# MoE block pipeline: placement of the token gather and its evacuation across the tensor, scalar and vector streams, together with the waits after the last block and the final RMSNorm

A Trainium2 kernel in raw Bass, reviewed for correctness before it was run.

## The reference

~~~python
import math
import jax, jax.numpy as jnp
from jax import lax
import numpy as np
D_MODEL = 1024
BATCH = 1
SEQ = 256
DEPTH = 2
N_HEADS = 8
HEAD_DIM = 64
V_HEAD_DIM = 2 * HEAD_DIM
ATTN_QK_W = N_HEADS * 2 * HEAD_DIM
ATTN_V_W = N_HEADS * V_HEAD_DIM
Q_BLOCK = 128
CONV_W = 1024
CONV_K = 3
NUM_BUCKETS = 32
MAX_DISTANCE = 128
FF_DENSE = 2816
N_EXPERTS = 8
TOP_K = 2
FF_EXPERT = 3584
RMS_EPS = 1e-6
IN_W = 2 * ATTN_QK_W + ATTN_V_W + 3 * CONV_W + 2 * D_MODEL
N_DENSE_LAYERS = (DEPTH + 1) // 2
N_MOE_LAYERS = DEPTH // 2
kernel_name = "hybrid_diffattn_shortconv_moe_trunk"
def lambda_init_fn(layer_idx):
    return 0.8 - 0.6 * math.exp(-0.3 * layer_idx)
def rmsnorm(x, g):
    xf = x.astype(jnp.float32)
    y = xf * lax.rsqrt(jnp.mean(xf * xf, axis=-1, keepdims=True) + RMS_EPS)
    return (y * g.astype(jnp.float32)).astype(x.dtype)
def t5_causal_bucket(dist):
    max_exact = NUM_BUCKETS // 2
    is_small = dist < max_exact
    d = jnp.maximum(dist, 1).astype(jnp.float32)
    large = max_exact + (jnp.log(d / max_exact) / math.log(MAX_DISTANCE / max_exact)
                         * (NUM_BUCKETS - max_exact)).astype(jnp.int32)
    large = jnp.minimum(large, NUM_BUCKETS - 1)
    return jnp.where(is_small, dist, large)
def diff_attention(q, k, v, bias_dist, lam, lam_init, subln_g):
    B, S = q.shape[0], q.shape[1]
    nblk = S // Q_BLOCK
    scale = HEAD_DIM ** -0.5
    qb = q.reshape(B, nblk, Q_BLOCK, N_HEADS, 2, HEAD_DIM).swapaxes(0, 1)
    kf = k.astype(jnp.float32)
    vf = v.astype(jnp.float32)
    kpos = jnp.arange(S, dtype=jnp.int32)
    g = subln_g.astype(jnp.float32) * (1.0 - lam_init)
    def one_block(args):
        blk, qblk = args
        qpos = blk * Q_BLOCK + jnp.arange(Q_BLOCK, dtype=jnp.int32)
        dist = qpos[:, None] - kpos[None, :]
        bias = bias_dist[:, jnp.maximum(dist, 0)]
        s = jnp.einsum('bqhmd,bkhmd->bhmqk', qblk.astype(jnp.float32) * scale, kf)
        s = s + bias[None, :, None]
        s = jnp.where(dist >= 0, s, -jnp.inf)
        p = jax.nn.softmax(s, axis=-1)
        w = p[:, :, 0] - lam * p[:, :, 1]
        o = jnp.einsum('bhqk,bkhe->bqhe', w, vf)
        o = o * lax.rsqrt(jnp.mean(o * o, axis=-1, keepdims=True) + RMS_EPS) * g
        return o
    out = lax.map(one_block, (jnp.arange(nblk, dtype=jnp.int32), qb))
    return out.swapaxes(0, 1).reshape(B, S, ATTN_V_W).astype(q.dtype)
def short_gated_conv(h, gate_b, gate_c, conv_w):
    u = gate_c * h
    up = jnp.pad(u, ((0, 0), (CONV_K - 1, 0), (0, 0)))
    S = h.shape[1]
    y = conv_w[0] * up[:, 0:S] + conv_w[1] * up[:, 1:S + 1] + conv_w[2] * up[:, 2:S + 2]
    return gate_b * y
def swiglu(h, w_gu, w_down):
    gu = h @ w_gu
    g, u = jnp.split(gu, 2, axis=-1)
    return (jax.nn.silu(g) * u) @ w_down
def moe_swiglu(h, router_w, w_gu, w_down):
    B, S, D = h.shape
    xf = h.reshape(B * S, D)
    logits = (xf @ router_w).astype(jnp.float32)
    top_v, top_i = lax.top_k(logits, TOP_K)
    gates = jax.nn.softmax(top_v, axis=-1)
    cw = jnp.sum(jax.nn.one_hot(top_i, N_EXPERTS, dtype=jnp.float32) * gates[..., None], axis=1)
    cw = cw.astype(h.dtype)
    out = jnp.zeros_like(xf)
    for e in range(N_EXPERTS):
        out = out + cw[:, e:e + 1] * swiglu(xf, w_gu[e], w_down[e])
    return out.reshape(B, S, D)
def setup_inputs(seed: int = 0) -> dict:
    key = jax.random.key(seed)
    ks = jax.random.split(key, 17)
    f32 = jnp.float32
    nrm = lambda k, shape, s: (jax.random.normal(k, shape, f32) * s)
    x = jax.random.normal(ks[0], (BATCH, SEQ, D_MODEL), f32)
    rel_bias = nrm(ks[1], (NUM_BUCKETS, N_HEADS), 0.5)
    mix_norm_g = 1.0 + nrm(ks[2], (DEPTH, D_MODEL), 0.02)
    w_in = nrm(ks[3], (DEPTH, D_MODEL, IN_W), D_MODEL ** -0.5)
    lam_qk = nrm(ks[4], (DEPTH, 4, HEAD_DIM), 0.1)
    subln_g = 1.0 + nrm(ks[5], (DEPTH, V_HEAD_DIM), 0.02)
    conv_w = nrm(ks[6], (DEPTH, CONV_K, CONV_W), CONV_K ** -0.5)
    w_o_attn = nrm(ks[7], (DEPTH, ATTN_V_W, D_MODEL), ATTN_V_W ** -0.5)
    w_o_conv = nrm(ks[8], (DEPTH, CONV_W, D_MODEL), CONV_W ** -0.5)
    w_o = nrm(ks[9], (DEPTH, D_MODEL, D_MODEL), D_MODEL ** -0.5)
    ffn_norm_g = 1.0 + nrm(ks[10], (DEPTH, D_MODEL), 0.02)
    dense_w_gate_up = nrm(ks[11], (N_DENSE_LAYERS, D_MODEL, 2 * FF_DENSE), D_MODEL ** -0.5)
    dense_w_down = nrm(ks[12], (N_DENSE_LAYERS, FF_DENSE, D_MODEL), FF_DENSE ** -0.5)
    router_w = nrm(ks[13], (N_MOE_LAYERS, D_MODEL, N_EXPERTS), D_MODEL ** -0.5)
    expert_w_gate_up = nrm(ks[14], (N_MOE_LAYERS, N_EXPERTS, D_MODEL, 2 * FF_EXPERT), D_MODEL ** -0.5)
    expert_w_down = nrm(ks[15], (N_MOE_LAYERS, N_EXPERTS, FF_EXPERT, D_MODEL), FF_EXPERT ** -0.5)
    final_norm_g = 1.0 + nrm(ks[16], (D_MODEL,), 0.02)
    return {"x": x, "rel_bias": rel_bias, "mix_norm_g": mix_norm_g, "w_in": w_in,
            "lam_qk": lam_qk, "subln_g": subln_g, "conv_w": conv_w,
            "w_o_attn": w_o_attn, "w_o_conv": w_o_conv, "w_o": w_o,
            "ffn_norm_g": ffn_norm_g, "dense_w_gate_up": dense_w_gate_up,
            "dense_w_down": dense_w_down, "router_w": router_w,
            "expert_w_gate_up": expert_w_gate_up, "expert_w_down": expert_w_down,
            "final_norm_g": final_norm_g}
def reference(x, rel_bias, mix_norm_g, w_in, lam_qk, subln_g, conv_w, w_o_attn, w_o_conv, w_o,
              ffn_norm_g, dense_w_gate_up, dense_w_down, router_w, expert_w_gate_up,
              expert_w_down, final_norm_g):
    B, S, D = x.shape
    dists = jnp.arange(S, dtype=jnp.int32)
    bias_dist = rel_bias.astype(jnp.float32)[t5_causal_bucket(dists)].T
    offs = np.cumsum([ATTN_QK_W, ATTN_QK_W, ATTN_V_W, CONV_W, CONV_W, CONV_W, D_MODEL]).tolist()
    for l in range(DEPTH):
        h = rmsnorm(x, mix_norm_g[l])
        z = h @ w_in[l]
        q, k, v, ch, cb, cc, ga, gc = jnp.split(z, offs, axis=-1)
        q = q.reshape(B, S, N_HEADS, 2, HEAD_DIM)
        k = k.reshape(B, S, N_HEADS, 2, HEAD_DIM)
        v = v.reshape(B, S, N_HEADS, V_HEAD_DIM)
        lq = lam_qk[l].astype(jnp.float32)
        lam_init = lambda_init_fn(l)
        lam = jnp.exp(jnp.sum(lq[0] * lq[1])) - jnp.exp(jnp.sum(lq[2] * lq[3])) + lam_init
        a = diff_attention(q, k, v, bias_dist, lam, lam_init, subln_g[l])
        c = short_gated_conv(ch, cb, cc, conv_w[l])
        merged = jax.nn.sigmoid(ga) * (a @ w_o_attn[l]) + jax.nn.sigmoid(gc) * (c @ w_o_conv[l])
        x = x + merged @ w_o[l]
        h = rmsnorm(x, ffn_norm_g[l])
        if l % 2 == 0:
            f = swiglu(h, dense_w_gate_up[l // 2], dense_w_down[l // 2])
        else:
            f = moe_swiglu(h, router_w[l // 2], expert_w_gate_up[l // 2], expert_w_down[l // 2])
        x = x + f
    return rmsnorm(x, final_norm_g)
_drawn_inputs = setup_inputs
def setup_inputs(seed=0):
    import zlib
    import numpy as np
    out = dict(_drawn_inputs(seed))
    spreads = {}
    factors = {}
    for name, (base, spread) in spreads.items():
        noise = np.random.default_rng([zlib.crc32(name.encode()), seed]).standard_normal(out[name].shape)
        drawn = base * np.exp(spread * noise) if base else spread * noise
        out[name] = __import__('jax').numpy.asarray(drawn.astype(out[name].dtype))
    for name, factor in factors.items():
        out[name] = (out[name] * factor).astype(out[name].dtype)
    return out
~~~

## The kernel before

This version passed the check below.

Parts that the change does not touch are left out, as marked.

~~~python
import math
from contextlib import ExitStack
import concourse.bass as bass
from concourse import mybir
P = 128
F32 = mybir.dt.float32
F32R = mybir.dt.float32r
I32 = mybir.dt.int32
ALU = mybir.AluOpType
ACT = mybir.ActivationFunctionType
AX = mybir.AxisListType.X
D = 1024
SEQ = 256
TT = SEQ // P
KC = D // P
HEADS = 8
HD = 64
NBUCKETS = 32
EPS = 1e-6
DEPTH = 2
FF = 2816
FE = 3584
EXPERTS = 8
CHUNK = 512
HALF = 2048
RAW = 6
SPLIT = 3
FFW = 256
FSTEPS = FF // FFW
MSTEPS = FE // CHUNK
SLOTS = 3
COLS = EXPERTS + SLOTS + 1
LINE = 384
BIG = 1e30
MIX_HALVES = 44
DENSE_HALVES = 3 * FSTEPS
BLOCK_HALVES = 6 * MSTEPS
CYCLES = BLOCK_HALVES // RAW
# ... lines 39 to 41 left out
UNIT = [("q", 0), ("k", 0), ("v", 0), ("q", 1), ("k", 1), ("v", 1), ("ch", 0), ("cc", 0), ("cb", 0),
        ("ch", 1), ("cc", 1), ("cb", 1), ("ga", 0), ("ga", 1), ("gc", 0), ("gc", 1),
        ("conv", 0), ("conv", 1), ("attn", 0), ("attn", 1), ("wo", 0), ("wo", 1)]
UNITS = len(UNIT)
W_IN_COL = {"q": 0, "k": D, "v": 2 * D, "ch": 3 * D, "cb": 4 * D, "cc": 5 * D, "ga": 6 * D, "gc": 7 * D}
S_CONV, S_ATTN, S_WO = (2 * UNIT.index((kind, 0)) for kind in ("conv", "attn", "wo"))
# ... lines 48 to 66 left out
JOBS = mixer_jobs()
JOB_BANKS = {"scores": (4, 5), "turn_w": (6,), "values": (7,), "turn_a": (6,),
             "turn_qk": (4, 5), "turn_u": (4, 5), "turn_b": (4, 5), "turn_m": (6, 7)}
TURNS_OF_ROWS = ("turn_qk", "turn_u", "turn_b")
# ... lines 71 to 80 left out
BANK_AT, JOB_BEFORE, BANK_USES, LAST_JOB = count_bank_uses()
ROW_UNITS = [("q", 0), ("k", 0), ("q", 1), ("k", 1), ("cb", 0), ("cb", 1)]
ACT_ROWS = {(layer, u): 2 * (6 * layer + i + 1) for layer in range(DEPTH) for i, u in enumerate(ROW_UNITS)}
NORM_AT = {0: 0, 1: MIX_HALVES, 2: MIX0[1], 3: MOE0}
NORM_BANK = {0: 0, 1: 4, 2: 0, 3: 4}
X_ADDS = {1: 4, 2: 8, 3: 12}
def lambda_init(layer):
    return 0.8 - 0.6 * math.exp(-0.3 * layer)
def build(nc, x, rel_bias, mix_norm_g, w_in, lam_qk, subln_g, conv_w, w_o_attn, w_o_conv, w_o,
          ffn_norm_g, dense_gu, dense_down, router_w, expert_gu, expert_down, final_norm_g,
          bucket_of, out):
    lines = nc.dram_tensor("bias_lines", (HEADS, P, LINE), F32, kind="Internal").ap()
    with ExitStack() as ctx:
        def sb(name, shape, dt=F32):
            return ctx.enter_context(nc.sbuf_tensor(name, shape, dt))
        def sem(name):
            return ctx.enter_context(nc.semaphore(name))
# ... lines 98 to 100 left out
        X = sb("X", [P, TT, D])
# ... lines 102 to 133 left out
        recip = sb("recip", [P, 4])
        ssq = sb("ssq", [P, 2])
        nw = [sb(f"nw{i}", [P, 2]) for i in range(2)]
        nwi = sb("nwi", [P, 2], I32)
# ... lines 138 to 168 left out
        bank = [ctx.enter_context(nc.psum_tensor(f"bank{b}", [P, CHUNK], F32)) for b in range(8)]
# ... lines 170 to 175 left out
        def quad(ap):
            return ap.rearrange("p (c n) -> p c n", n=P)
        hrow, merged = tok_d(q_buf), tok_d(k_buf)
        qT, kT = k_tok(q_buf), k_tok(k_buf)
        v_rows, sig_conv = tok_d(v_buf), tok_d(k_buf)
        sig_attn = (tok_c(part), tok_c(rows))
        gain = yT[:, :]
        yTv = yT[:, :].rearrange("p (c t) -> p c t", t=SEQ)
        relb_bc = v_buf[0:64, 0:HEADS * P].rearrange("b (h p) -> b h p", p=P)
# ... lines 185 to 194 left out
        x_in = [sem(f"x_in{t}") for t in range(TT)]
        relb_in, bucket_in, lam_in, sub_in, conv_in, rtr_in, gain_in = (
            sem(n) for n in ("relb_in", "bucket_in", "lam_in", "sub_in", "conv_in", "rtr_in", "gain_in"))
        line_out, bias_in, out_sent = sem("line_out"), sem("bias_in"), sem("out_sent")
        landed = [sem(f"landed{i}") for i in range(RAW)]
# ... lines 200 to 210 left out
        x_new = sem("x_new")
        ss_ready, hrow_ready, norm_ps = sem("ss_ready"), sem("hrow_ready"), sem("norm_ps")
        hT_hi_ready, hT_lo_ready = sem("hT_hi_ready"), sem("hT_lo_ready")
        act_rows, dve_rows = sem("act_rows"), sem("dve_rows")
# ... lines 215 to 229 left out
        e_silu, e_rows, e_turn, e_hi, e_lo = sem("e_silu"), sem("e_rows"), sem("e_turn"), sem("e_hi"), sem("e_lo")
        y_hi_ready, y_lo_ready, scatter_ps, x_add = sem("y_hi_ready"), sem("y_lo_ready"), sem("scatter_ps"), sem("x_add")
        pick_r_ready, pick_ready = sem("pick_r_ready"), sem("pick_ready")
        spread_ps, spread_ready = sem("spread_ps"), sem("spread_ready")
        gather_ps, xg_act, xg_dve = sem("gather_ps"), sem("xg_act"), sem("xg_dve")
        col_ready, moe_step = sem("col_ready"), sem("moe_step")
        early_raw = {MOE0 + RAW // 2: v_buf[:, :],
                     MOE0 + RAW // 2 + 1: bias[:, :, :].rearrange("p h j -> p (h j)")[:, 0:HALF],
                     MOE0 + RAW // 2 + 2: k_buf[:, :]}
        def load_half(sp, n, src, cyc=0, slot_free=False):
            if n >= RAW and not slot_free:
                sp.wait_ge(lo_ready, n - RAW + 1 + RAW * cyc)
            dst = w_raw[:, n % RAW, :]
# ... lines 243 to 316 left out
        def _(sp):
            for t in range(TT):
                sp.dma_start(X[:, t, :], x[0, P * t:P * t + P, :]).then_inc(x_in[t], 16)
            sp.dma_start(gain, mix_norm_g[0].partition_broadcast(P)).then_inc(gain_in, 16)
            load_half(sp, 0, mixer_source(0, 0))
            load_half(sp, 1, mixer_source(0, 1))
# ... lines 323 to 348 left out
            for s in range(MIX_HALVES):
                load_half(sp, MIX0[1] + s, mixer_source(1, s))
            def stream_expert(e, b, opening=False):
                gu = expert_gu[0, e].rearrange("(k p) (two n) -> p k two n", p=P, two=2)
                down = expert_down[0, e].rearrange("(j p) n -> p j n", p=P)
# ... lines 354 to 362 left out
                for i in range(3):
                    load_half(sp, MOE0 + i, gate_up(i, 0), CYCLES * b)
                if opening:
                    job_in_bank(sp, 1, ("values", HEADS - 1), 7)
                    load_early(sp, MOE0 + 3, gate_up(3, 0))
# ... lines 368 to 387 left out
                for i in range(2):
                    load_half(sp, MOE0 + BLOCK_HALVES - 2 + i, down_rows(i, MSTEPS - 1), CYCLES * b)
            stream_expert(0, 0, opening=True)
            with sp.Fori(1, EXPERTS) as b:
                stream_expert(b, b)
            sp.wait_ge(route_ready, 1)
            blocks = sp.value_load(ctl_i[0:1, 0:1], min_val=EXPERTS, max_val=EXPERTS + SLOTS)
            with sp.If(blocks > EXPERTS):
                with sp.Fori(EXPERTS, blocks) as b:
                    e = sp.value_load(ctl_i[0:1, bass.ds(b - (EXPERTS - 1), 1)], min_val=0, max_val=EXPERTS - 1)
                    stream_expert(e, b)
            for t in range(TT):
                sp.wait_ge(hrow_ready, 2 * 4 + t + 1)
                sp.dma_start(out[0, P * t:P * t + P, :], hrow[:, t, :]).then_inc(out_sent, 16)
            sp.wait_ge(out_sent, 16 * TT)
        @block.gpsimd
        def _(pool):
# ... lines 405 to 458 left out
            for t in range(TT):
                pool.wait_ge(hr_hi_ready, t + 1)
                pool.tensor_tensor(hr_lo[:, t, :], hrow[:, t, :], hr_hi[:, t, :], ALU.subtract).then_inc(hr_lo_ready, 1)
            pool.wait_ge(places_out, 1)
            chain(pool.tensor_scalar(over[:, :], places[:, 2, :], float(P), None, ALU.is_gt))
# ... lines 464 to 491 left out
        def _(act):
# ... lines 493 to 506 left out
            def norm_sums(q, t):
                if q == 0:
                    act.wait_ge(x_in[t], 16)
                elif t == 0:
                    act.wait_ge(hrow_ready, 2 * q)
                if q:
                    act.wait_ge(x_new, X_ADDS[q] - 2 * (TT - 1 - t))
                if q or t:
                    act.wait_ge(ss_ready, 2 * q + t)
                act.activation(part[:, :], X[:, t, :], ACT.Square,
                               accum_out=ssq[:, t:t + 1]).then_inc(ss_ready, 1)
            def norm_hi(q, t):
                for g in range(2):
# ... lines 520 to 534 left out
            def next_gain(q, source):
                act.wait_ge(hrow_ready, 2 * q)
                act.wait_ge(cT_lo_ready, q + 1)
                act.dma_start(gain, source.partition_broadcast(P)).then_inc(gain_in, 16)
            def mixer(layer):
                n0 = MIX0[layer]
# ... lines 541 to 663 left out
                        split_hi(act, n + 3, it)
                        split_hi(act, n + 4, it)
                        act.wait_ge(half_used, n + 2 + RAW * it)
                        silu(m)
                turn_hi(FSTEPS - 1)
            def experts():
                act.wait_ge(hrow_ready, 8)
                for t in range(TT):
                    act.activation(hr_hi[:, t, :], hrow[:, t, :], ACT.Copy).then_inc(hr_hi_ready, 1)
                split_hi(act, MOE0 + 2)
                act.wait_ge(gap_ready, 1)
                act.activation(gap[:, :], gap[:, :], ACT.Exp).then_inc(gap_exp, 1)
                act.wait_ge(seats_ready, 1)
                act.activation(places[:, :, :].rearrange("p a e -> p (a e)"), bank[5][:, 0:3 * EXPERTS],
                               ACT.Copy).then_inc(places_out, 1)
                def gathered(g):
                    for i, b, dst in ((0, 6, xg_hi[:, 0:CHUNK]), (2, 3, xg_lo[:, 0:CHUNK])):
                        act.wait_ge(gather_ps, 4 * g + i + 1)
                        act.activation(dst, bank[b][:, :], ACT.Copy).then_inc(xg_act, 1)
                def take_y(b):
                    act.wait_ge(half_used, MOE0 + BLOCK_HALVES * b)
                    act.wait_ge(spread_ready, 2 * b)
                    for hf in range(2):
                        act.activation(y_hi[:, CHUNK * hf:CHUNK * (hf + 1)], bank[4 + hf][:, :], ACT.Copy,
                                       scale=gate[:, 0:1]).then_inc(y_hi_ready, 1)
                def silu(b, m):
                    act.wait_ge(e_rows, MSTEPS * b + m + 1)
                    act.activation(part[:, 0:CHUNK], bank[0][:, :], ACT.Silu).then_inc(e_silu, 1)
                def turn_hi(b, m):
                    act.wait_ge(e_turn, MSTEPS * b + m + 1)
                    act.activation(ffT_hi, bank[2][:, :], ACT.Copy).then_inc(e_hi, 1)
                def block(b, opening=False):
                    c = CYCLES * b
                    if not opening:
                        split_hi(act, MOE0, c)
                        split_hi(act, MOE0 + 1, c)
                        take_y(b)
                        split_hi(act, MOE0 + 2, c)
                    for i in range(3, 6):
                        split_hi(act, MOE0 + i, c, early=opening)
                    act.wait_ge(half_used, MOE0 + 4 + BLOCK_HALVES * b)
                    silu(b, 0)
                    act.wait_ge(spread_ps, b + 1)
                    act.activation(spread_r, bank[7][:, 0:SEQ].rearrange("p (t j) -> p t j", t=TT),
                                   ACT.Copy).then_inc(spread_ready, 1)
                    act.activation(gate[:, :], bank[7][:, SEQ:SEQ + 1], ACT.Copy).then_inc(spread_ready, 1)
                    with act.Fori(1, MSTEPS) as m:
                        cm = c + m - 1
                        split_hi(act, MOE0 + 6, cm)
                        turn_hi(b, m - 1)
                        for i in range(7, 11):
                            split_hi(act, MOE0 + i, cm)
                        act.wait_ge(half_used, MOE0 + 8 + RAW * cm)
                        silu(b, m)
                        split_hi(act, MOE0 + 11, cm)
                    turn_hi(b, MSTEPS - 1)
                    gathered(b + 1)
                act.wait_ge(moe_init, 1)
                gathered(0)
                block(0, opening=True)
                with act.Fori(1, EXPERTS) as b:
                    block(b)
                act.wait_ge(route_ready, 1)
                blocks = act.value_load(ctl_i[0:1, 0:1], min_val=EXPERTS, max_val=EXPERTS + SLOTS)
                with act.If(blocks > EXPERTS):
                    with act.Fori(EXPERTS, blocks) as b:
                        block(b)
                take_y(blocks)
                return blocks
            norm(0)
            mixer(0)
            norm(1)
            act.wait_ge(hrow_ready, 4)
            act.dma_start(gain, mix_norm_g[1].partition_broadcast(P)).then_inc(gain_in, 16)
            dense()
            norm(2)
            mixer(1)
            norm(3)
            act.wait_ge(hrow_ready, 8)
            act.dma_start(gain, final_norm_g.partition_broadcast(P)).then_inc(gain_in, 16)
            blocks = experts()
            act.wait_ge(e_rows, MSTEPS * EXPERTS)
            for t in range(TT):
                act.wait_ge(x_add, 4 * blocks + 2 * (t + 1))
                act.activation(part[:, :], X[:, t, :], ACT.Square, accum_out=ssq[:, t:t + 1]).then_inc(ss_ready, 1)
                act.wait_ge(ss_ready, 8 + t + 1)
        @block.vector
        def _(dve):
            count = [0]
            def chain(ins):
                count[0] += 1
                ins.then_inc(dve_step, 1)
                dve.wait_ge(dve_step, count[0])
            def rsqrt_of(sums, scale, t_):
                v, t, y = nw[0][:, t_], nw[1][:, t_], nwi[:, t_].bitcast(F32)
                chain(dve.tensor_scalar(v, sums, scale, EPS, ALU.mult, ALU.add))
# ... lines 760 to 765 left out
                return y
            def norm_rows(q, t):
                dve.wait_ge(ss_ready, 2 * q + t + 1)
                y = rsqrt_of(ssq[:, t:t + 1], 1.0 / D, slice(t, t + 1))
                dve.wait_ge(gain_in, 16 * (q + 1))
                dve.scalar_tensor_tensor(out=hrow[:, t, :], in0=X[:, t, :], scalar=y, in1=gain,
                                         op0=ALU.mult, op1=ALU.mult).then_inc(hrow_ready, 1)
            def add_sums(q, t):
                if t == 0:
# ... lines 775 to 777 left out
                for hf in range(2):
                    b = 4 + 2 * t + hf if q == 2 else 2 * hf + t
                    cols = slice(CHUNK * hf, CHUNK * (hf + 1))
                    dve.tensor_tensor(X[:, t, cols], X[:, t, cols], bank[b][:, :], ALU.add).then_inc(x_new, 1)
            def norm_lo(q, t):
# ... lines 783 to 788 left out
            def norm(q):
                if q:
                    add_sums(q, 0)
                norm_rows(q, 0)
                if q:
                    add_sums(q, 1)
                    norm_lo(q, 0)
                norm_rows(q, 1)
                if q == 0:
                    split_lo(dve, 0)
# ... lines 799 to 801 left out
            def mixer(layer):
                n0 = MIX0[layer]
                for s in range(MIX_HALVES + 1):
# ... lines 805 to 826 left out
                    for u in range(UNITS):
# ... lines 828 to 831 left out
                        if kind == "wo":
                            continue
                        cols = slice(CHUNK * i, CHUNK * (i + 1))
                        if kind in ("cc", "conv", "attn"):
                            dve.wait_ge(half_used, n0 + s)
# ... lines 837 to 985 left out
            def experts():
                for sm, n in ((e_rows, 1), (e_lo, 1), (y_hi_ready, 2), (scatter_ps, 4), (x_add, 4)):
                    dve.sem_inc(sm, n)
                dve.sem_inc(moe_init, 1)
                split_lo(dve, MOE0 + 2)
                route()
                def make_pick(g, rest_only=False):
                    dve.tensor_copy(seat[:, :], seats[:, :, bass.ds(g, 1)].rearrange("p c o -> p (c o)")).then_inc(col_ready, 1)
                    dve.wait_ge(col_ready, g + 1)
                    for t in range(TT):
                        dve.tensor_scalar(pick[:, t, :], iota_1[:, :], seat[:, t:t + 1], None,
                                          ALU.is_equal).then_inc(pick_ready, 1)
                        if not rest_only:
                            dve.tensor_scalar(pick_r[:, t, :], iota_1[:, :], seat[:, t:t + 1], None,
                                              ALU.is_equal).then_inc(pick_r_ready, 1)
                def gathered(g):
                    for i, b, dst in ((1, 7, xg_hi[:, CHUNK:D]), (3, 6, xg_lo[:, CHUNK:D])):
                        dve.wait_ge(gather_ps, 4 * g + i + 1)
                        dve.tensor_copy(dst, bank[b][:, :]).then_inc(xg_dve, 1)
                def take_y(b):
                    for hf in range(2):
                        dve.wait_ge(y_hi_ready, 2 * b + hf + 1)
                        dve.scalar_tensor_tensor(out=y_lo[:, CHUNK * hf:CHUNK * (hf + 1)], in0=bank[4 + hf][:, :],
                                                 scalar=gate[:, 0:1], in1=y_hi[:, CHUNK * hf:CHUNK * (hf + 1)],
                                                 op0=ALU.mult, op1=ALU.subtract).then_inc(y_lo_ready, 1)
                def add_scattered(b):
                    for i, bk in enumerate((6, 7, 3, 6)):
                        t, hf = i // 2, i % 2
                        dve.wait_ge(scatter_ps, 4 * b + i + 1)
                        dve.tensor_tensor(X[:, t, CHUNK * hf:CHUNK * (hf + 1)], X[:, t, CHUNK * hf:CHUNK * (hf + 1)],
                                          bank[bk][:, :], ALU.add).then_inc(x_add, 1)
                def gated(b, m):
                    dve.wait_ge(e_silu, MSTEPS * b + m + 1)
                    dve.wait_ge(e_lo, MSTEPS * b + m + 1)
                    dve.tensor_tensor(rows[:, 0:CHUNK], bank[1][:, :], part[:, 0:CHUNK], ALU.mult).then_inc(e_rows, 1)
                def turn_lo(b, m):
                    dve.wait_ge(e_hi, MSTEPS * b + m + 1)
                    dve.tensor_tensor(ffT_lo, bank[2][:, :], ffT_hi, ALU.subtract).then_inc(e_lo, 1)
                def block(b, opening=False):
                    c = CYCLES * b
                    if not opening:
                        split_lo(dve, MOE0, c)
                        split_lo(dve, MOE0 + 1, c)
                        take_y(b)
                        split_lo(dve, MOE0 + 2, c)
                    for i in range(3, 6):
                        split_lo(dve, MOE0 + i, c, early=opening)
                    gated(b, 0)
                    if not opening:
                        add_scattered(b)
                    dve.wait_ge(route_ready, 1)
                    dve.wait_ge(spread_ps, b + 1)
                    make_pick(b + 1)
                    with dve.Fori(1, MSTEPS) as m:
                        cm = c + m - 1
                        split_lo(dve, MOE0 + 6, cm)
                        turn_lo(b, m - 1)
                        for i in range(7, 11):
                            split_lo(dve, MOE0 + i, cm)
                        gated(b, m)
                        split_lo(dve, MOE0 + 11, cm)
                    turn_lo(b, MSTEPS - 1)
                    gathered(b + 1)
                make_pick(0, rest_only=True)
                gathered(0)
                block(0, opening=True)
                with dve.Fori(1, EXPERTS) as b:
                    block(b)
                blocks = dve.value_load(ctl_i[0:1, 0:1], min_val=EXPERTS, max_val=EXPERTS + SLOTS)
                with dve.If(blocks > EXPERTS):
                    with dve.Fori(EXPERTS, blocks) as b:
                        block(b)
                take_y(blocks)
                add_scattered(blocks)
            def constants():
                dve.wait_ge(lam_in, 16)
                for i in range(2):
                    chain(dve.tensor_tensor(lamq[:, :, 2 * i, :], lamq[:, :, 2 * i, :], lamq[:, :, 2 * i + 1, :], ALU.mult))
                    chain(dve.tensor_reduce(lam4[:, i, :], lamq[:, :, 2 * i, :], AX, ALU.add))
                dve.sem_inc(lam_sums, 1)
                dve.wait_ge(sub_in, 16)
                for l in range(DEPTH):
                    chain(dve.tensor_scalar(gsub[:, l, :], gsub[:, l, :], 1.0 - lambda_init(l), None, ALU.mult))
                dve.sem_inc(gsub_ready, 1)
            def lambdas():
                dve.wait_ge(lam_exp, 1)
                chain(dve.tensor_tensor(neg_lam[:, :], lam4[:, 1, :], lam4[:, 0, :], ALU.subtract))
                for l in range(DEPTH):
                    chain(dve.tensor_scalar(neg_lam[:, l:l + 1], neg_lam[:, l:l + 1], lambda_init(l), None, ALU.subtract))
            chain(dve.memset(zero_r[:, :].bitcast(F32), 0.0))
            chain(dve.memset(relb[NBUCKETS:64, :], -BIG))
            norm(0)
            dve.wait_ge(relb_in, 16)
            dve.tensor_copy(relb_bc, relb[:, :].unsqueeze(2).to_broadcast([64, HEADS, P])).then_inc(relb_ready, 1)
            mixer(0)
            norm(1)
            dve.sem_inc(d_rows, 1)
            dve.sem_inc(d_lo, 1)
            dense()
            norm(2)
            mixer(1)
            norm(3)
            experts()
            norm_rows(4, 0)
            norm_rows(4, 1)
        @block.tensor
        def _(pe):
            def bias_lines():
                n = DEPTH * 3 * KC
                pe.wait_ge(conv_in, 16)
                pe.transpose(bank[4][:, LINE:LINE + n], conv_rows[:, :], ident[0:n, 0:n]).then_inc(conv_ps, 1)
                pe.wait_ge(bucket_in, 16)
                pe.wait_ge(relb_ready, 1)
                for h in range(HEADS):
                    if h >= 4:
                        pe.wait_ge(line_sb, h - 3)
                    if h == 4:
                        pe.wait_ge(conv_sb, 1)
                    pe.matmul(bank[4 + h % 4][:, 0:LINE], relb_bc[0:NBUCKETS + 1, h, :], bucket,
                              start=True, stop=True).then_inc(line_ps, 1)
            def norm_turn(q, t):
                pe.wait_ge(hrow_ready, 2 * q + t + 1)
                for g in range(2):
                    for c in range(4):
                        k = 4 * g + c
                        ins = pe.transpose(bank[NORM_BANK[q] + 2 * t + g][:, P * c:P * c + P], hrow[:, t, P * k:P * k + P], ident[:, :])
                    ins.then_inc(norm_ps, 1)
            def mixer(layer):
                n0 = MIX0[layer]
                def half(s, tiles, chunks=range(4)):
                    u, hf = unit_of(s)
                    hi, lo = {"conv": (k_tok(cT_hi), k_tok(cT_lo)),
                              "attn": (k_tok(aT_hi), k_tok(aT_lo))}.get(UNIT[u][0], (k_tok(hT_hi), k_tok(hT_lo)))
                    pe.wait_ge(lo_ready, n0 + s + 1)
                    for t in tiles:
                        for c in chunks:
                            k = 4 * hf + c
                            whi, wlo = half_parts(n0 + s, 4, c)
                            ins = product(pe, bank[2 * (u % 2) + t][:, :], hi[:, k, P * t:P * t + P],
                                          lo[:, k, P * t:P * t + P], whi, wlo, k == 0, k == KC - 1)
                    return ins
                norm_turn(2 * layer, 0)
                for s in range(MIX_HALVES):
# ... lines 1129 to 1157 left out
                    for job in JOBS[s]:
# ... lines 1159 to 1186 left out
                        if kind == "scores":
                            pe.wait_ge(qk_ready, 8 * layer + (4 if i < 4 else 8))
                            for m in range(2):
                                r = slice(HD * m, HD * m + HD)
                                pe.matmul(bank[4 + m][:, 0:P], qT[r, i, 0:P], kT[r, i, 0:P], start=True, stop=True)
                                pe.matmul(bank[4 + m][:, P:LINE], qT[r, i, P:SEQ], kT[r, i, 0:SEQ],
# ... lines 1193 to 1198 left out
                        if kind == "values":
                            pe.wait_ge(wgtT_ready, head + 1)
                            pe.wait_ge(v_ready, 4 * layer + (2 if i < 4 else 4))
                            e = slice(P * i, P * i + P)
                            pe.matmul(bank[7][:, 0:P], wgtT[:, 0:P], v_rows[:, 0, e], start=True, stop=True)
                            pe.matmul(bank[7][:, P:2 * P], wgtT[:, P:2 * P], v_rows[:, 0, e], start=True, stop=False)
# ... lines 1205 to 1211 left out
            def dense():
# ... lines 1213 to 1247 left out
                def down(n, cyc, m, closing=False):
                    pe.wait_ge(lo_ready, n + 1 + RAW * cyc)
                    pe.wait_ge(d_lo, m + 2)
                    for t in range(TT):
                        for j in range(2):
                            whi, wlo = half_parts(n, 2, j)
                            at = slice(SEQ * j + P * t, SEQ * j + P * t + P)
                            for hf in range(2):
                                cols = slice(CHUNK * hf, CHUNK * (hf + 1))
                                ins = product(pe, bank[4 + 2 * t + hf][:, :], ffT_hi[:, at], ffT_lo[:, at],
                                              whi[:, cols], wlo[:, cols], False, False)
# ... lines 1259 to 1272 left out
            def experts():
                pe.wait_ge(rtr_lo_ready, 1)
                hi, lo = k_tok(hT_hi), k_tok(hT_lo)
                for t in range(TT):
                    norm_turn(3, t)
                    pe.wait_ge(hT_lo_ready, 12 + 2 * (t + 1))
                    for k in range(KC):
                        at = slice(P * t, P * t + P)
                        pe.matmul(bank[t][:, 0:2 * EXPERTS], hi[:, k, at],
                                  rtr_parts[:, k, :, :].rearrange("p a e -> p (a e)"),
# ... lines 1283 to 1287 left out
                pe.wait_ge(const_ready, 4)
                for dst, terms in ((slice(0, 8), ((before, 0),)), (slice(8, 16), ((ones, 0), (before, 1))),
                                   (slice(16, 24), ((ones, 0), (ones, 1)))):
                    for i, (left, t) in enumerate(terms):
                        ins = pe.matmul(bank[5][:, dst], left[:, :], mask[:, t, :], start=i == 0, stop=i == len(terms) - 1)
                ins.then_inc(place_ps, 1)
                def gather(g):
                    pe.wait_ge(pick_r_ready, 2 * g + 2)
                    for i, (src, k0, b) in enumerate(((hr_hi, 0, 6), (hr_hi, 4, 7), (hr_lo, 0, 3), (hr_lo, 4, 6))):
                        if i == 3:
                            pe.wait_ge(xg_act, 2 * g + 1)
                        for c in range(4):
                            for t in range(TT):
# ... lines 1301 to 1304 left out
                def up(n, cyc, b):
                    for hf in range(2):
                        pe.wait_ge(lo_ready, n + hf + 1 + RAW * cyc)
                        for c in range(4):
                            k = 4 * hf + c
                            whi, wlo = half_parts(n + hf, 4, c)
                            at = slice(P * k, P * k + P)
                            ins = product(pe, bank[b][:, :], xg_hi[:, at], xg_lo[:, at], whi, wlo, k == 0, k == KC - 1)
                        ins.then_inc(half_used, 1)
# ... lines 1314 to 1316 left out
                        ins = pe.transpose(bank[2][:, P * j:P * j + P], rows[:, P * j:P * j + P], ident[:, :])
                    ins.then_inc(e_turn, 1)
                def down(n, cyc, b, m):
                    pe.wait_ge(e_lo, MSTEPS * b + m + 2)
                    for i in range(2):
                        pe.wait_ge(lo_ready, n + i + 1 + RAW * cyc)
                        for j in range(2):
                            whi, wlo = half_parts(n + i, 2, j)
                            at = slice(P * (2 * i + j), P * (2 * i + j) + P)
                            for hf in range(2):
                                cols = slice(CHUNK * hf, CHUNK * (hf + 1))
                                ins = product(pe, bank[4 + hf][:, :], ffT_hi[:, at], ffT_lo[:, at],
                                              whi[:, cols], wlo[:, cols], False, False)
                        ins.then_inc(half_used, 1)
                def scatter(b, i):
                    t, hf = i // 2, i % 2
                    bk = (6, 7, 3, 6)[i]
                    if i == 3:
                        pe.wait_ge(x_add, 4 * b + 1)
                    cols = slice(CHUNK * hf, CHUNK * (hf + 1))
                    pe.matmul(bank[bk][:, :], spread_r[:, t, :], y_hi[:, cols], start=True, stop=False)
                    pe.matmul(bank[bk][:, :], spread_r[:, t, :], y_lo[:, cols], start=False,
                              stop=True).then_inc(scatter_ps, 1)
                def spread(b, opening):
                    if not opening:
                        pe.wait_ge(x_add, 4 * b + 2)
                    pe.wait_ge(pick_ready, 2 * b + 2)
                    for t in range(TT):
                        pe.transpose(bank[7][:, P * t:P * t + P], pick[:, t, :], ident[:, :])
                    for t in range(TT):
                        ins = pe.matmul(bank[7][:, SEQ:SEQ + 1], pick[:, t, :], seat[:, TT + t:TT + t + 1],
                                        start=t == 0, stop=t == TT - 1)
                    ins.then_inc(spread_ps, 1)
                pe.wait_ge(hr_lo_ready, 2)
                pe.wait_ge(moe_init, 1)
                def block(b, opening=False):
                    c = CYCLES * b
                    pe.wait_ge(xg_act, 2 * b + 2)
                    pe.wait_ge(xg_dve, 2 * b + 2)
                    up(MOE0, c, 0)
                    up(MOE0 + 2, c, 1)
                    if opening:
                        pe.wait_ge(places_out, 1)
                    else:
                        pe.wait_ge(y_lo_ready, 2 * b)
                    for hf in range(2):
                        pe.matmul(bank[4 + hf][:, :], zero_r[:, 0:P], zero_r[:, :], start=True, stop=False,
                                  skip_group_check=True)
                    if not opening:
                        for i in range(3):
                            scatter(b, i)
                    turn(b, 0)
                    if not opening:
                        scatter(b, 3)
                    spread(b, opening)
                    with pe.Fori(1, MSTEPS) as m:
                        cm = c + m - 1
                        up(MOE0 + 4, cm, 0)
                        up(MOE0 + 6, cm, 1)
                        down(MOE0 + 8, cm, b, m - 1)
                        turn(b, m)
                    pe.wait_ge(spread_ready, 2 * b + 2)
                    if not opening:
                        pe.wait_ge(x_add, 4 * b + 4)
                    gather(b + 1)
                    down(MOE0 + BLOCK_HALVES - 2, c, b, MSTEPS - 1)
                gather(0)
                block(0, opening=True)
                with pe.Fori(1, EXPERTS) as b:
                    block(b)
                pe.wait_ge(route_ready, 1)
                blocks = pe.value_load(ctl_i[0:1, 0:1], min_val=EXPERTS, max_val=EXPERTS + SLOTS)
                with pe.If(blocks > EXPERTS):
                    with pe.Fori(EXPERTS, blocks) as b:
                        block(b)
                pe.wait_ge(y_lo_ready, 2 * blocks)
                pe.wait_ge(xg_act, 2 * blocks + 2)
                pe.wait_ge(xg_dve, 2 * blocks + 2)
                for i in range(4):
                    scatter(blocks, i)
            pe.wait_ge(const_ready, 4)
            mixer(0)
            dense()
            mixer(1)
            experts()
def bucket_lines():
    import numpy as np
    dist = SEQ - 1 - np.arange(LINE)
    exact = NBUCKETS // 2
    d = np.maximum(dist, 1).astype(np.float32)
    large = exact + (np.log(d / np.float32(exact)) / np.float32(math.log(128 / exact))
                     * np.float32(NBUCKETS - exact)).astype(np.int32)
    bucket = np.where(dist < exact, dist, np.minimum(large, NBUCKETS - 1))
    bucket = np.where(dist < 0, NBUCKETS, bucket)
    return (np.arange(NBUCKETS + 1)[:, None] == bucket[None, :]).astype(np.float32)
_INS = ["x", "rel_bias", "mix_norm_g", "w_in", "lam_qk", "subln_g", "conv_w", "w_o_attn", "w_o_conv", "w_o",
        "ffn_norm_g", "dense_w_gate_up", "dense_w_down", "router_w", "expert_w_gate_up", "expert_w_down",
        "final_norm_g"]
def kernel(**inputs):
    import numpy as np
    import concourse.bacc as bacc
    from concourse.bass_utils import run_bass_kernel_spmd as run
    nc = bacc.Bacc("TRN2", target_bir_lowering=False, num_devices=1, dynamic_dma_scratch_size=1024)
    arrays, args = {}, []
    for name in _INS:
        arrays[f"in_{name}"] = np.ascontiguousarray(inputs[name])
        args.append(nc.dram_tensor(f"in_{name}", arrays[f"in_{name}"].shape, F32, kind="ExternalInput").ap())
    arrays["bucket_of"] = bucket_lines()
    args.append(nc.dram_tensor("bucket_of", arrays["bucket_of"].shape, F32, kind="ExternalInput").ap())
    out = nc.dram_tensor("out", (1, SEQ, D), F32, kind="ExternalOutput").ap()
    build(nc, *args, out)
    return run(nc, [arrays], core_ids=[0]).results[0]["out"]
~~~

## The change

Each expert block now gathers its own tokens at its start, instead of the previous block gathering them ahead of its closing down-projection. This removes the separate `gather(0)` prologue and the unused gather for a block past the last one. PE then drains banks 6, 7 and 3 with direct waits on `spread_ready` and `x_add` before the final scatter. The final norm computes both token tiles' inverse roots in one two-column `rsqrt_of` call, which halves that chain of small vector instructions.

~~~diff
--- before.py
+++ after.py
@@ -697,8 +697,10 @@
                     if not opening:
                         split_hi(act, MOE0, c)
                         split_hi(act, MOE0 + 1, c)
                         take_y(b)
+                    gathered(b)
+                    if not opening:
                         split_hi(act, MOE0 + 2, c)
                     for i in range(3, 6):
                         split_hi(act, MOE0 + i, c, early=opening)
                     act.wait_ge(half_used, MOE0 + 4 + BLOCK_HALVES * b)
@@ -716,11 +718,9 @@
                         act.wait_ge(half_used, MOE0 + 8 + RAW * cm)
                         silu(b, m)
                         split_hi(act, MOE0 + 11, cm)
                     turn_hi(b, MSTEPS - 1)
-                    gathered(b + 1)
                 act.wait_ge(moe_init, 1)
-                gathered(0)
                 block(0, opening=True)
                 with act.Fori(1, EXPERTS) as b:
                     block(b)
                 act.wait_ge(route_ready, 1)
@@ -1026,8 +1026,10 @@
                     if not opening:
                         split_lo(dve, MOE0, c)
                         split_lo(dve, MOE0 + 1, c)
                         take_y(b)
+                    gathered(b)
+                    if not opening:
                         split_lo(dve, MOE0 + 2, c)
                     for i in range(3, 6):
                         split_lo(dve, MOE0 + i, c, early=opening)
                     gated(b, 0)
@@ -1044,11 +1046,9 @@
                             split_lo(dve, MOE0 + i, cm)
                         gated(b, m)
                         split_lo(dve, MOE0 + 11, cm)
                     turn_lo(b, MSTEPS - 1)
-                    gathered(b + 1)
                 make_pick(0, rest_only=True)
-                gathered(0)
                 block(0, opening=True)
                 with dve.Fori(1, EXPERTS) as b:
                     block(b)
                 blocks = dve.value_load(ctl_i[0:1, 0:1], min_val=EXPERTS, max_val=EXPERTS + SLOTS)
@@ -1085,10 +1085,14 @@
             norm(2)
             mixer(1)
             norm(3)
             experts()
-            norm_rows(4, 0)
-            norm_rows(4, 1)
+            dve.wait_ge(ss_ready, 2 * 4 + TT)
+            y = rsqrt_of(ssq[:, 0:TT], 1.0 / D, slice(0, TT))
+            dve.wait_ge(gain_in, 16 * 5)
+            for t in range(TT):
+                dve.scalar_tensor_tensor(out=hrow[:, t, :], in0=X[:, t, :], scalar=y[:, t:t + 1], in1=gain,
+                                         op0=ALU.mult, op1=ALU.mult).then_inc(hrow_ready, 1)
         @block.tensor
         def _(pe):
             def bias_lines():
                 n = DEPTH * 3 * KC
@@ -1350,8 +1354,12 @@
                 pe.wait_ge(hr_lo_ready, 2)
                 pe.wait_ge(moe_init, 1)
                 def block(b, opening=False):
                     c = CYCLES * b
+                    if not opening:
+                        pe.wait_ge(spread_ready, 2 * b)
+                        pe.wait_ge(x_add, 4 * b)
+                    gather(b)
                     pe.wait_ge(xg_act, 2 * b + 2)
                     pe.wait_ge(xg_dve, 2 * b + 2)
                     up(MOE0, c, 0)
                     up(MOE0 + 2, c, 1)
@@ -1374,14 +1382,9 @@
                         up(MOE0 + 4, cm, 0)
                         up(MOE0 + 6, cm, 1)
                         down(MOE0 + 8, cm, b, m - 1)
                         turn(b, m)
-                    pe.wait_ge(spread_ready, 2 * b + 2)
-                    if not opening:
-                        pe.wait_ge(x_add, 4 * b + 4)
-                    gather(b + 1)
                     down(MOE0 + BLOCK_HALVES - 2, c, b, MSTEPS - 1)
-                gather(0)
                 block(0, opening=True)
                 with pe.Fori(1, EXPERTS) as b:
                     block(b)
                 pe.wait_ge(route_ready, 1)
@@ -1389,10 +1392,10 @@
                 with pe.If(blocks > EXPERTS):
                     with pe.Fori(EXPERTS, blocks) as b:
                         block(b)
                 pe.wait_ge(y_lo_ready, 2 * blocks)
-                pe.wait_ge(xg_act, 2 * blocks + 2)
-                pe.wait_ge(xg_dve, 2 * blocks + 2)
+                pe.wait_ge(spread_ready, 2 * blocks)
+                pe.wait_ge(x_add, 4 * blocks)
                 for i in range(4):
                     scatter(blocks, i)
             pe.wait_ge(const_ready, 4)
             mixer(0)
~~~

## The check

The check is the build for the chip, then a run in the instruction-level simulator with its race detector on. The run must end, and the outputs must be finite and agree with the reference within bounds. The ways it can end:

A. it passes
B. a data race: two accesses to the same memory (SBUF, PSUM or DRAM) that nothing orders, a PSUM bank conflict among them
C. a semaphore race: a wait that different increments can meet, or an increment or clear that is not ordered with a wait and can change what the wait sees
D. deadlock or hang: instructions wait on each other for ever, whether the build finds the cycle, the simulator stops, or the run times out
E. NaN or inf turns up in an output or on the way
F. wrong values: finite, but they differ from the reference by more than the check allows
G. a read of memory that was never written or still holds another tile's data, or an access out of bounds
H. the build refuses the kernel: no space, an operand or instruction that the hardware rules do not allow, or a check of the builder such as low-precision accumulation
I. the chip stops the program with an error

## The review, before the run

**Gather banks 6, 7, 3, 6.** PE writes them in `gather(b)`; ACT and DVE evacuate them in `gathered(b)`.
- The previous readers are the adds of `add_scattered(b-1)` and ACT's reads of bank 7 for `spread_r` and `gate`.
- `x_add` is seeded with 4 and gains 4 per non-opening block, so it stands at 4b when block b opens. `pe.wait_ge(x_add, 4 * b)` therefore covers all four adds, and at b=1 the seed meets it.
- ACT adds two to `spread_ready` per block, so `pe.wait_ge(spread_ready, 2 * b)` covers bank 7.
- The bank 6 reuse inside the gather waits for `xg_act >= 2b+1`, which is ACT's first copy of this gather.
- `scatter(b, ·)` and `spread(b)` write these banks only after `xg_act` and `xg_dve` reach 2b+2.

**`xg_hi`, `xg_lo`.** The copies wait on `gather_ps` at 4b+i+1. PE issues `gather(b)` after every `up` of block b-1, so the old contents have been read. One gather and one evacuation per block keep the counts exact: 4, 2 and 2.

**`pick_r`, `pick`, `seat`.** DVE rewrites them in `make_pick(b + 1)` after `spread_ps >= b+1`. `gather(b)` now sits in block b, but PE still issues it before `spread(b)`, so that wait still covers its reads. `gather(b)` needs `pick_r_ready >= 2b+2`, supplied in block b-1. The last `make_pick(blocks)` has no reader, and its column is at most 11 of `COLS` = 12.

**Deadlock.** This is the place of least trust, because ACT and DVE now reach `gathered(b)` only after two splits and `take_y(b)`.
- ACT's `take_y` needs `half_used >= MOE0 + 42b`. The closing `down` of block b-1 supplies it, and PE now issues that before `gather(b)`.
- That `down` needs `e_lo >= 7b+1`. The seed of 1 plus seven `turn_lo` calls per block gives exactly that, before DVE leaves block b-1.
- With three split slots, halves 42 and 43 of the stream need halves 39 and 40 used. Both precede the gather on PE.
- Half 44 needs half 41. It is split after `gathered(b)`, and only `up(MOE0 + 2)` wants it.
- PE's mid-gather wait needs only ACT's first copy. No cycle is left.
- The old order already let half 43 depend on a `down` issued after the gather. Split reuse therefore cannot have rested on the moved `gathered` call.

**Banks 4 and 5.** The closing `down` finishes before `take_y`, and the zeroing matmuls still wait for `y_lo_ready >= 2b`. The gather touches neither bank.

**Opening block.** All three engines run `gathered(0)` or `gather(0)` in the same relative position as before, after `moe_init` and, on PE, after `hr_lo_ready`.

**Tail.** No gather is outstanding, so dropping the `xg_*` waits is right.
- `spread_ready >= 2*blocks` orders `spread_r` and bank 7.
- `x_add >= 4*blocks` orders banks 3 and 6.
- `y_lo_ready >= 2*blocks` orders `y_lo`, and `y_hi` through DVE's wait on `y_hi_ready`.
- `scatter_ps` ends at 4*blocks+4, as `add_scattered(blocks)` expects.

These hold for 8 to 11 blocks, whether or not the `If` is taken.

**Final norm.**
- `ss_ready` is 8 after four norms and 10 after ACT's two Squares, so `2 * 4 + TT` waits for both columns of `ssq`.
- ACT's second Square waits for `x_add >= 4*blocks+4`, so there is no cycle with DVE, which has already issued its adds.
- `nw` and `nwi` are [P, 2] and the helper takes a slice. `y[:, t:t + 1]` is a valid [P, 1] scalar.
- Every step of the helper shown is chained with a semaphore, so `y` is complete before use.
- `gain_in` at 80 is the fifth load. `hrow_ready` reaches 9 and 10, as the output DMAs expect.
- The hidden middle of `rsqrt_of` could use a per-partition scalar that breaks at width 2. Its slice parameter and the tile width argue against that.

**Numerics.** The operations per column are unchanged. Nothing new is read before it is written.

A 91%, B 3%, C 1%, D 2%, E 0.5%, F 1%, G 0.5%, H 1%, I 0%.

Forecast: A

## The result

The version passed the check.

## Which parts matter

Each of these was run through the same check:

- the change without its part at lines 1089 to 1090 (from `norm_rows(4, 0)`) of the kernel before: passed the check
- the change without its part at lines 1354 to 1354 (from `pe.wait_ge(xg_act, 2 * b + 2)`) of the kernel before: deadlocked ("DeadlockException: Deadlock detected! / simulate(): machine quiescent with 12 timeline(s) still parked — deadlock: /   core 0 I-2311: parked on SemWait { wait: SyncWait { sync_type: semaphore, id: 207, ant_name: Some("gather_ps"), wait_mode: sem_ge_imm, wait_value: Some(1), wait_reg: None }, receive_overhead_ns: 8 }")
- the change without its part at lines 1378 to 1394 (from `pe.wait_ge(spread_ready, 2 * b + 2)`) of the kernel before: failed with a data race ("PsumBankConflict: PSUM bank conflict (core 0): DVE READ(bank6) and the earlier PE WRITE(bank6) both use PSUM bank 6, partitions 0-31, and nothing orders them: the earlier instruction is PE instruction #3977 and engine DVE is only synchronized with PE instructions through #3974. Two engines may not access one 2048-byte PSUM bank within the same 32-partition quadrant at the same time, reads included and whether or not their bytes overlap (here partitions 0-127 on PE and 0-127 on DVE): the bank is one single-ported RAM per partition and the hardware does no")

## Why

**One gather for one evacuation.** The evidence is clearest here. `gather` is PE's producer and `gathered` on ACT and DVE is its consumer. After the change each runs once per block, with the same b.

Two runs remove one half of the PE move.
- Without the part at line 1354, PE has no gather left, because `gather(0)` and `gather(b + 1)` are also gone. ACT, in code order, enters `block(0, opening=True)` and reaches `gathered(0)`, whose first wait is `gather_ps` at 4·0+0+1 = 1. PE enters its own block 0 and first meets `pe.wait_ge(xg_act, 2 * b + 2)`, which only ACT's copies can raise. The report shows a parked wait on `gather_ps` with value 1. DVE's first value is 2, so that wait is ACT's.
- Without the part at lines 1378 to 1394, every block is gathered twice, and the run ended in a bank 6 conflict between a PE write and a DVE read. A plausible reading is that a repeated gather writes bank 6 again before DVE's copy of the fourth group. The report does not say which DVE instruction it was, since `add_scattered` also reads bank 6.

**Banks 6, 7 and 3 at the block's start.** Block b-1 leaves `x_add` at 4b (seed 4, plus 4 for each non-opening block) and `spread_ready` at 2b. PE waits for exactly these before `gather(b)`.

By program order on each engine, the order may also be carried a second way. In block b-1, `turn_lo` follows `add_scattered` on DVE and `turn_hi` follows the `spread_r` and `gate` copies on ACT. PE's `down` waits for `e_lo`, which depends on both. No run drops these two waits alone, so whether either is needed is not settled.

**The longer path to `gathered(b)`.** ACT and DVE first split two halves and run `take_y(b)`. What they need from PE comes from the last `down` calls of block b-1 (half 39 in the loop's last trip, halves 40 and 41 in the closing one), all of which PE now issues before `gather(b)`. The closing `down` waits for `e_lo` at 7b+1, which the seed and seven `turn_lo` calls per block supply before DVE leaves block b-1.

A small slip would have closed a cycle: placing `gathered(b)` after `for i in range(3, 6)`. With `SPLIT = 3`, half 45 of the stream takes the slot of half 42. That half is used by `up(MOE0, c, 0)`, and in code order this stands behind `pe.wait_ge(xg_act, 2 * b + 2)`. Not run, and inferred in part, since the body of `split_hi` is left out.

**The tail.** ACT and DVE now raise `xg_act` and `xg_dve` to 2·blocks in all. Keeping the old wait for `2 * blocks + 2` after removing the spare gather could never be met. Not run by itself: the run that restored the old tail restored the old gathers too.

**Final norm.** `2 * 4 + TT` is 10, so both columns of `ssq` are written before the two-column `rsqrt_of`. The full version passed, and so did the version with the two `norm_rows(4, …)` calls, so both forms pass this check. Waiting only for 9 would let DVE read column 1 too early. Not run.

**Not settled.** No run shows whether the inputs took the branch `blocks > EXPERTS`. For 9 to 11 blocks the argument rests on counting alone.

## On a chip

The Trainium skill (PSUM — Partial Sum Buffer) says that a bank collision on the chip raises an error and can return wrong data, so the ordering of banks 6, 7 and 3 must also hold for block counts this run may not have reached; for those it rests on the counts in the code. Whether the new order is faster on a chip rests on nothing shown.

## The review in hindsight

The forecast was right. The step that the runs bear on most directly is "One gather and one evacuation per block keep the counts exact: 4, 2 and 2": the two failing runs broke exactly that balance, once with no gather and once with two.

The deadlock paragraph also did its work by ordering the closing `down` before `gather(b)` and checking `e_lo` at 7b+1.

The step on banks 6, 7 and 3 was right: the `x_add` and `spread_ready` waits cover the earlier reads. It does not mention that the `e_lo` increments PE waits for in block b-1 come, in program order, after the same DVE adds and ACT copies, so these waits may be redundant.

## What to carry to other kernels

When a producer step moves from the end of one loop trip to the start of the next, check where every consumer now stands and count one producing call for one consuming call, prologue and epilogue included. Here a missing gather deadlocked and a doubled gather ended in a PSUM bank conflict. Then check that nothing the consumer must wait for first, directly or through another engine, is issued by the producer's engine after the point where that engine waits for the consumer.
